# A change to a kernel

A Trainium2 kernel in raw Bass. Each change is traced through the code before it is run; then its result is given, and at the end why.

## The inputs

From the reference program:

~~~python
D_MODEL = 1024
BATCH = 1
SEQ = 512
DEPTH = 2
MIX_WIDTH = D_MODEL
MLA_HEADS = 8
MLA_NOPE_DIM = 64
MLA_ROPE_DIM = 32
MLA_V_DIM = 64
MLA_Q_LORA = 384
MLA_KV_LORA = 256
MLA_WIDTH = MLA_HEADS * MLA_V_DIM
ROPE_THETA = 10000.0
Q_BLOCK = 128
CONV_CH = MIX_WIDTH - MLA_WIDTH
CONV_GROUPS = 8
CONV_K = 31
IN_COLS = MLA_Q_LORA + MLA_KV_LORA + MLA_ROPE_DIM + 2 * CONV_CH
D_FF = 2816
FFN_CONV_K = 3
EPS = 1e-6
DEPTH_2 = 1
HEAD_DIM = 64
N_HEADS = D_MODEL // HEAD_DIM
NSA_HEADS = N_HEADS // 2
SWA_HEADS = N_HEADS - NSA_HEADS
NSA_KV = 2
NSA_GROUP = NSA_HEADS // NSA_KV
SWA_KV = 2
SWA_GROUP = SWA_HEADS // SWA_KV
MIX_WIDTH_2 = (NSA_HEADS + SWA_HEADS) * HEAD_DIM
SWA_WINDOW = 128
NSA_WINDOW = 512
CMP_LEN = 32
CMP_STRIDE = 16
CMP_HIDDEN = 256
SLC_BLOCK = 64
SLC_TOPK = 16
NSA_BRANCHES = 3
BAND_QBLOCK = 128
SLC_QCHUNK = 64
CONV_WIDTH = 3
RMS_EPS = 1e-6
NEG = -1e30
BIG = 1e9
IN_WIDTH = int(sum(IN_SIZES))
IN_SPLITS = [int(v) for v in np.cumsum(IN_SIZES)[:-1]]
def setup_inputs(seed=0):
    out = dict(first_inputs(seed))
    for name, value in second_inputs(seed + 1).items():
        if name != "x":
            out[name + "_2"] = value
    return out
def setup_inputs(seed=0):
    import zlib
    import numpy as np
    out = dict(_drawn_inputs(seed))
    spreads = {}
    factors = {'g_mix': 5.745,
     'g_q': 8.0,
     'g_kv': 8.0,
     'g_conv_ln': 4.236,
     'b_conv_ln': 3.011,
     'g_ffn': 3.615,
     'b_dw_ffn': 2.997,
     'swa_sinks_2': 5.153,
     'conv_b_2': 3.495,
     'b_dw_conv': 3.233}
    for name, (base, spread) in spreads.items():
        noise = np.random.default_rng([zlib.crc32(name.encode()), seed]).standard_normal(out[name].shape)
        drawn = base * np.exp(spread * noise) if base else spread * noise
        out[name] = __import__('jax').numpy.asarray(drawn.astype(out[name].dtype))
    for name, factor in factors.items():
        out[name] = (out[name] * factor).astype(out[name].dtype)
    return out
~~~

## The kernel

This version passes the check below. Parts that the changes do not touch are left out, as marked.

~~~python
import concourse.bass as bass
from concourse import mybir
from contextlib import ExitStack, contextmanager
import numpy as np
P = 128
D, SEQ, DEPTH = 1024, 512, 2
KD = D // P
NT = SEQ // P
EPS = 1e-6
H, NOPE, ROPE, VD = 8, 64, 32, 64
HQ = NOPE + ROPE
QL, KVL = 384, 256
KQ, KKV = QL // P, KVL // P
# ... lines 14 to 18 left out
FF = 2816
KF = FF // P
RAW = 4
SPL = 2
# ... lines 23 to 30 left out
SLABS = S_DN + 4 * KD
GROUPS = SLABS // RAW
# ... lines 33 to 36 left out
Q_O = Q_VAR + KD + 1
Q_DN = Q_O + KD + 1
# ... lines 39 to 56 left out
LCOLS = 384
# ... lines 58 to 61 left out
C2_APRE, C2_APOST, C2_NSA, C2_SWA, C2_FPRE, C2_FPOST, C2_FIN, C2_BFFN = (
# ... lines 63 to 75 left out
S2_DN = S2_UP + 2 * KF
G2 = DEPTH * GROUPS
SC_CMP, SC_SLC, SC_WIN, SC_SWA = range(4)
PAIRS = H2 // 2
UNITS = [(b, c, t) for c in range(PAIRS) for t in range(NT) for b in (SC_SLC, SC_WIN)] + \
    [(SC_SWA, c, t) for c in range(PAIRS) for t in range(NT)]
U_NSA = 2 * PAIRS * NT
# ... lines 83 to 87 left out
K_EYE, K_SWAP, K_DIAG, K_PREV, K_CMP, K_ROWV, K_INVF, K_TURN, K_SIGN, K_COS, K_SIN = (
    0, 128, 256, 384, 512, 512 + NT * NC, 637, 638, 639, 640, 1152)
KCOLS = 1664
class Tally:
    def __init__(self, sem, before, per):
        self.sem, self.before, self.per = sem, before, per
    def at(self, layer, n):
        return layer * self.per + (n + self.before)
class Link:
    def __init__(self, eng, sem):
        self.eng, self.sem, self.base, self.n, self.total = eng, sem, 0, 0, 0
# ... lines 99 to 104 left out
    def loop(self, trips, per):
        outer, before = self.base + self.n, self.total
# ... lines 107 to 111 left out
def build(nc, A, out):
# ... lines 113 to 115 left out
    with ctx:
# ... lines 117 to 121 left out
        H_HI = -(-nc.sbuf_base // 32) * 32
# ... lines 123 to 128 left out
        cols = sb("cols", [P, C2 + LCOLS])
        lc = sb("lc", [P, LCOLS])
        ones = sb("ones", [P, P])
        epsc = sb("epsc", [P, 1])
        r_in = sb("r_in", [P, NT])
        trig = sb("trig", [P, SEQ])
        tz = sb("tz", [P, 4, SEQ])
        ssq = sb("ssq", [P, SEQ])
        sq = sb("sq", [P, SEQ])
        rstd = sb("rstd", [P, 2, SEQ])
        zr = sb("zr", [P, 2, SEQ])
# ... lines 140 to 150 left out
        eye = const[:, K_EYE:K_EYE + P]
# ... lines 152 to 154 left out
        def at(name, shape, off, dt=f32):
            n = int(np.prod(shape[1:])) * 4
            assert off + n <= ARENA, (name, off + n)
            return nc.alloc_sbuf_tensor_at(name, shape, dt, offset=A0 + off)
        KB = 1024
        x_in = at("x_in", [P, NT, D], 0)
        rows = at("rows", [P, 9, P], 16 * KB)
        pos_i = at("pos_i", [P, SEQ], 24 * KB, i32)
        ang = at("ang", [P, SEQ], 26 * KB)
        turns = at("turns", [P, SEQ], 28 * KB)
# ... lines 165 to 171 stand in the diff
        c_lo = at("c_lo", [P, KQ + KKV, SEQ], 20 * KB, f32r)
        pr = at("pr", [P, 3, SEQ], 10 * KB)
        pt = at("pt", [P, 2, SEQ], 20 * KB)
        qT = at("qT", [P, H, SEQ], 30 * KB)
        kT = at("kT", [P, H, SEQ], 46 * KB)
# ... lines 177 to 181 left out
        a_hi = at("a_hi", [P, KF, SEQ], 0, f32r)
        a_lo = at("a_lo", [P, KF, SEQ], 44 * KB, f32r)
# ... lines 184 to 189 left out
        ct_all = at("ct_all", [P, PAIRS, NT, 2, P], 38 * KB)
        yw = at("yw", [P, PAIRS, SEQ], 38 * KB)
        yn = at("yn", [P, PAIRS, SEQ], 74 * KB)
# ... lines 193 to 197 left out
        pt2 = at("pt2", [P, 2, 2 * NT, P], 66 * KB)
        cs = at("cs", [P, 2, H2 * NC], 28 * KB)
        mix = at("mix", [P, KD, SEQ], 68 * KB)
        hid = at("hid", [P, 4, 2 * NC], 84 * KB)
        kcT = at("kcT", [P, 2 * NC], 85 * KB)
# ... lines 203 to 214 stand in the diff
            return Tally(sem(name), before, per)
        hi_ready = tally("hi_ready", 0, SLABS)
        lo_ready = tally("lo_ready", RAW, SLABS)
        slab_used = tally("slab_used", 0, SLABS)
        loaded = [sem(f"loaded{i}") for i in range(3)]
        rows_ready = [sem(f"rows_ready{i}") for i in range(DEPTH + 1)]
# ... lines 221 to 228 left out
        x_done = tally("x_done", KD, 2 * KD)
        ssq_done = tally("ssq_done", 0, Q_DN)
        stat_done = tally("stat_done", 0, 6)
        rstd_done = tally("rstd_done", 0, 5)
# ... lines 233 to 265 left out
        u_lo = tally("u_lo", 0, KC)
        z1_done = tally("z1_done", 0, 2 * KF)
        zr_done = tally("zr_done", 0, 2 * KF)
        z_done = tally("z_done", 4, 2 * KF)
        g_done = tally("g_done", 0, KF)
# ... lines 271 to 276 stand in the diff
        rc_done = tally("rc_done")
        sw_done = tally("sw_done")
        rope_done = tally("rope_done")
        v2_done, gate_done = tally("v2_done"), tally("gate_done")
        w2_ready, sinks_ready = sem("w2_ready"), sem("sinks_ready")
        vg_ready = [sem(f"vg_ready{i}") for i in range(RAW)]
# ... lines 283 to 322 left out
        def split_aps(g, n0):
# ... lines 324 to 327 left out
            if n0 == S_UQ - 1:
                src = lambda a, b: lambda w: w[:, n0 % w.shape[1], 0:KD * P].rearrange("p (k o n) -> p k o n", k=KD, o=1)[
                    :, :, :, a:b].to_broadcast([P, KD, 2, b - a])
                dst = lambda a, b: lambda w: w[:, n0 % w.shape[1], 0:KD * P].rearrange("p (k z h n) -> p k z h n", k=KD, z=2, h=2)[
# ... lines 332 to 334 left out
            if S_UQ <= n0 < S_UKV:
                src = lambda a, b: lambda w: w[:, n0 % w.shape[1], 0:KQ * 2 * HQ].rearrange("p (k h n) -> p k h n", k=KQ, h=2)[:, :, :, a:b]
                dst = lambda o, n, a, b: lambda w: w[:, n0 % w.shape[1], 0:KQ * 2 * P].rearrange("p (k n) -> p k n", k=KQ)[
# ... lines 338 to 344 left out
        def _(sp):
            def load(g, n0, dst, src):
                if n0 not in JOINED or isinstance(g, int):
                    sp.wait_ge(lo_ready.sem, g * RAW + (n0 + (n0 + 1 in JOINED and not isinstance(g, int)) - RAW + 1 + lo_ready.before))
                sp.dma_start(dst, src).then_inc(raw_ready[n0 % RAW], 16)
# ... lines 350 to 357 left out
            sp.dma_start(pos_i[:, :], A["positions"].to_broadcast([P, SEQ])).then_inc(loaded[2], 16)
            sp.dma_start(const[:, :], A["consts"]).then_inc(loaded[0], 16)
            sp.dma_start(x_in[:, :, :], A["x"][0].rearrange("(t p) d -> p t d", p=P)).then_inc(loaded[1], 16)
            sp.wait_ge(fixed_p.sem, 1)
            for b in range(1, DEPTH + 1):
                for dst, src in ROWS[b]:
                    sp.dma_start(dst, src).then_inc(rows_ready[b], 16)
            sp.dma_start(sinks[:, :], A["swa_sinks_2"].to_broadcast([P, H2])).then_inc(sinks_ready, 16)
            with sp.Fori(0, DEPTH) as L:
# ... lines 367 to 387 left out
                with sp.Fori(0, KD // 2) as i:
                    load_down(g + i * 2, S_DN, i, d_dn, L * KF)
            for i, (_, _, c) in enumerate(T_ORDER):
                load(G2, i, slot(i, KD, P), d_in2[:, :, c:c + P])
            for i in range(KD // VG_K):
                to, of = slot(S2_V + i, VG_K, VG), d_in2[:, i * VG_K:(i + 1) * VG_K, :]
                (o0, c0, n0), *more = VG_COLS
                load(G2, S2_V + i, to[:, :, o0:o0 + n0], of[:, :, c0:c0 + n0])
                for o, c, n in more:
                    sp.dma_start(to[:, :, o:o + n], of[:, :, c:c + n]).then_inc(vg_ready[(S2_V + i) % RAW], 16)
            sp.wait_ge(x_done.sem, x_done.at(DEPTH, 0))
            for dst, t in ((w2k[:, :, 0:HD2], 0), (w2k[:, :, HD2:], 0), (w2v[:, :, :], 1)):
                sp.dma_start(dst, A["cmp_w2_2"][0, t].rearrange("(m p) n -> p m n", p=P)).then_inc(w2_ready, 16)
            for t in range(2):
                for q in range(JS // 4):
                    load(G2, S2_CMP + t * (JS // 4) + q, slot(S2_CMP + t * (JS // 4) + q, 4, CHID),
                         A["cmp_w1_2"][0, t].rearrange("(j p) n -> p j n", p=P)[:, 4 * q:4 * q + 4, :])
            for m in range(KD):
                load(G2, S2_O + m, slot(S2_O + m, KD, P), d_out2[:, :, m * P:(m + 1) * P])
            with sp.Fori(0, KF // 2) as i:
# ... lines 408 to 416 stand in the diff
            def mm3(o, w, m, start, stop):
                (wh, wl), (mh, ml) = w, m
                mm(o, wh, mh, start=start, stop=False)
                mm(o, wh, ml, start=False, stop=False)
                return mm(o, wl, mh, start=False, stop=stop)
            def slab_ready(g, n0):
                pe.wait_ge(lo_ready.sem, g * RAW + (n0 + 1 + lo_ready.before))
            def sums(L, n_ready, n_free):
                pe.wait_ge(ssq_done.sem, ssq_done.at(L, n_ready - 1))
                if n_free is not None:
                    pe.wait_ge(rstd_done.sem, rstd_done.at(L, n_free))
                mm(STAT[:, :], ones[:, :], ssq[:, :], start=True, stop=False)
                pe.wait_ge(ssq_done.sem, ssq_done.at(L, n_ready))
                mm(STAT[:, :], ones[:, :], sq[:, :], start=False, stop=True).then_inc(stat_done.sem, 1)
            def sums_ring(n_free, use):
                pe.wait_ge(rstd_done.sem, rstd_done.at(N, n_free))
# ... lines 433 to 444 left out
            for c in range(KD):
                if c >= 4:
                    pe.wait_ge(x_done.sem, c - 3)
                for t in range(NT):
                    last = nc.tensor.transpose(bank[c % 4][:, t * P:(t + 1) * P], x_in[:, t, c * P:(c + 1) * P], eye)
# ... lines 450 to 452 left out
            mm(STAT[:, :], ones[:, :], spread[:, :, :].rearrange("p t n -> p (t n)"), start=True, stop=True).then_inc(stat_done.sem, 1)
            for b in range(1, DEPTH + 1):
                turn_rows(b)
            def up_slab(g, L, i, s, s0, order, k0, between=None):
                slab_ready(g, s0 + s)
                pe.wait_ge(z_done.sem, z_done.at(L, i * 4 + (s - 3)))
                w = parts(s0 + s, KD, P)
                for n, k in enumerate(order):
                    if k0 is not None:
                        pe.wait_ge(op_lo.sem, op_lo.at(L, k0 + n + 1))
                    last = mm3(bank[s][:, :], (w[0][:, k, :], w[1][:, k, :]), (h_hi[:, k, :], h_lo[:, k, :]),
                               n == 0, n == KD - 1)
                last.then_inc(slab_used.sem, 1)
# ... lines 466 to 472 stand in the diff
                    if s % 4 == 0:
                        pe.wait_ge(x_done.sem, x_done.at(L, i * 2 + (xn + m - 1)))
                    kk = sum(DN_K[:s % 4])
                    pe.wait_ge(al_done.sem, al_done.at(L, kk + DN_K[s % 4]))
                    w = parts(s0 + s, DN_K[s % 4], P)
                    for k in range(DN_K[s % 4]):
# ... lines 479 to 484 stand in the diff
                    slab_ready(g, S_IN + i)
                    if i >= 7:
                        was, wj = IN_ORDER[i - 7]
                        if was in "ag":
                            pe.wait_ge(u_done.sem, u_done.at(L, wj + 1))
# ... lines 490 to 497 left out
                    last.then_inc(slab_used.sem, 1)
                    if i == I_CQ:
                        sums(L, Q_CQ, 1)
                    if i == I_CKV:
                        sums(L, Q_CKV, 2)
                pe.wait_ge(c_copy.sem, c_copy.at(L, KQ + KKV))
                for j in range(H // 2):
# ... lines 505 to 517 left out
                    last.then_inc(slab_used.sem, 1)
# ... lines 519 to 521 left out
                for i in range(H // 2):
# ... lines 523 to 529 left out
                    last.then_inc(kp_done.sem if i < H // 2 - 1 else slab_used.sem, 1)
# ... lines 531 to 546 left out
                for t in range(NT):
                    tok = slice(t * P, (t + 1) * P)
# ... lines 549 to 553 left out
                    last.then_inc(vp_done.sem if t < NT - 1 else slab_used.sem, 1)
# ... lines 555 to 662 left out
            for i in range(KD // VG_K):
                slab_ready(G2, S2_V + i)
                w = parts(S2_V + i, VG_K, VG)
                for t in range(NT):
                    tok = slice(t * P, (t + 1) * P)
# ... lines 668 to 764 left out
            def values2(u):
# ... lines 766 to 770 left out
                tok = slice(t * P, (t + 1) * P)
# ... lines 772 to 778 left out
                if b == SC_SWA and t == 0:
                    pe.wait_ge(y_done.sem, y_done.at(N, max(PAIRS - 1, PAIRS + c)))
# ... lines 781 to 807 left out
            for m in range(2):
                out_part(m, PAIRS, KD).then_inc(slab_used.sem, 1)
            for m in range(2, KD):
                slab_ready(G2, S2_O + m)
                pe.wait_ge(mix_done.sem, m - 1)
                out_part(m, 0, KD).then_inc(slab_used.sem, 1)
            sums(N, 2 * (PAIRS + 1) + KD + 1, 4)
            pe.wait_ge(rstd_done.sem, rstd_done.at(N, 5))
            w = [parts(S2_UP + s, KD, P) for s in range(2)]
            for s in range(2):
                slab_ready(G2, S2_UP + s)
                pe.wait_ge(z_done.sem, z_done.at(N, s - 3))
            for k in range(KD):
                pe.wait_ge(xsq_done.sem, KD + k + 1)
                last = mm(STAT[:, :], ones[:, :], xsq[:, k % 4, :], start=k == 0, stop=k == KD - 1)
                last.then_inc(xsq_used.sem if k < KD - 1 else stat_done.sem, 1)
                pe.wait_ge(op_lo.sem, op_lo.at(N, 2 * KD + k + 1))
                for s in range(2):
                    last = mm3(bank[s][:, :], (w[s][0][:, k, :], w[s][1][:, k, :]), (h_hi[:, k, :], h_lo[:, k, :]),
                               k == 0, k == KD - 1)
                    if k == KD - 1:
                        last.then_inc(slab_used.sem, 1)
            for s in range(2, 4):
# ... lines 831 to 849 stand in the diff
            link = Link(act, act_link)
            act.wait_ge(fixed_p.sem, 1)
            for dst, src in ROWS[0]:
                act.dma_start(dst, src).then_inc(rows_ready[0], 16)
            def split(L, g, n0):
                act.wait_ge(raw_ready[n0 % RAW], (g + (n0 // RAW + 1)) * 16)
                if isinstance(g, int) and g == G2 and S2_V <= n0 < S2_CMP:
                    act.wait_ge(vg_ready[n0 % RAW], 16 * (len(VG_COLS) - 1))
                if not isinstance(g, int) and S_UKV <= n0 < S_O:
                    act.wait_ge(ukv_ready[n0 - S_UKV], (L + 1) * 16)
                if n0 >= SPL:
                    act.wait_ge(slab_used.sem, g * RAW + (n0 - SPL + 1))
                for dst, src in split_aps(g, n0):
                    last = A_(dst(w_hi), src(raw), ACT.Copy)
                last.then_inc(hi_ready.sem, 1)
            def log_exp_table():
                nc.scalar.preload_act_table_set("natural_log_exp_and_others")
            def inv_root(L, n_stat, n, width, table=False):
                if table:
                    log_exp_table()
                act.wait_ge(stat_done.sem, stat_done.at(L, n_stat))
                link(A_(rstd[:, n % 2, :], STAT[:, :], ACT.Ln, bias=epsc[:, :], scale=1.0 / width))
                A_(rstd[:, n % 2, :], rstd[:, n % 2, :], ACT.Exp, scale=-0.5).then_inc(rstd_done.sem, 1)
            def op_high(L, n, dst, c):
                act.wait_ge(op_f.sem, op_f.at(L, n + 1))
                A_(dst, tz[:, c % 4, :], ACT.Copy).then_inc(op_hi.sem, 1)
            def col_rows(b, n_turn):
                act.wait_ge(setup_t.sem, n_turn)
                A_(cols[:, b * LCOLS:(b + 1) * LCOLS], bank[4 + b][:, 0:LCOLS], ACT.Copy).then_inc(cols_done.sem, 1)
# ... lines 879 to 885 left out
            for t in range(NT):
                if t >= 1:
                    act.wait_ge(in_done.sem, t)
                A_(sq_in[:, :], x_in[:, t, :], ACT.Square, accum_out=r_in[:, t:t + 1]).then_inc(in_done.sem, 1)
            act.wait_ge(in_done.sem, NT)
            link(A_(r_in[:, :], r_in[:, :], ACT.Ln, bias=epsc[:, :], scale=1.0 / D))
            A_(r_in[:, :], r_in[:, :], ACT.Exp, scale=-0.5).then_inc(in_done.sem, 1)
# ... lines 893 to 897 left out
            A_(lc[:, :], cols[:, 0:LCOLS], ACT.Copy).then_inc(lc_done.sem, 1)
            def up(g, L, i, s0, c_w1, c_b, fn):
                for j in range(2):
                    for s in (2 * j, 2 * j + 1):
                        split(L, g, s0 + s + SPL)
                        act.wait_ge(zr_done.sem, zr_done.at(L, i * 4 + (s + 1)))
# ... lines 904 to 906 left out
                        A_(tz[:, s, :], zr[:, s % 2, :], ACT.Identity, bias=c_b(ch), scale=c_w1(ch)).then_inc(z1_done.sem, 1)
                    act.wait_ge(z_done.sem, z_done.at(L, i * 4 + (2 * j + 1)))
                    A_(tz[:, 2 * j, :], tz[:, 2 * j, :], fn).then_inc(g_done.sem, 1)
                    act.wait_ge(af_done.sem, af_done.at(L, i * 2 + (j + 1)))
                    A_(a_hi[:, bass.ds(i * 2 + j, 1), :], tz[:, 2 * j + 1:2 * j + 2, :], ACT.Copy).then_inc(ah_done.sem, 1)
            with link.loop(DEPTH, 5) as L:
# ... lines 913 to 915 left out
                for i, (kind, j) in enumerate(IN_ORDER):
                    split(L, g, S_IN + i + SPL)
                    if kind in "gc":
                        act.wait_ge(slab_used.sem, g * RAW + (S_IN + i + 1))
                    if kind == "g":
# ... lines 921 to 923 left out
                        A_(tz[:, j % 2, :], bank[i % 7][:, :], ACT.Sigmoid).then_inc(sig_done.sem, 1)
                        if j == KC - 1:
                            log_exp_table()
                    if kind == "c":
                        A_(craw[:, j, :], bank[i % 7][:, :], ACT.Copy).then_inc(c_copy.sem, 1)
# ... lines 929 to 939 left out
                for j in range(H // 2):
                    split(L, g, S_UQ + j + SPL)
                    act.wait_ge(slab_used.sem, g * RAW + (S_UQ + j + 1))
# ... lines 943 to 1014 left out
                A_(lc[:, :], cols[:, bass.ds((L + 1) * LCOLS, LCOLS)], ACT.Copy).then_inc(lc_done.sem, 1)
                inv_root(L, 7, 0, D, table=True)
            N = DEPTH
            def squares_ring(nx, use, high=None):
                for c in range(KD):
                    act.wait_ge(x_done.sem, x_done.at(N, nx + c + 1))
                    if c >= 4:
                        act.wait_ge(xsq_used.sem, use * (KD - 1) + c - 3)
                    A_(xsq[:, c % 4, :], x[:, c, :], ACT.Square).then_inc(xsq_done.sem, 1)
# ... lines 1024 to 1029 left out
            def step2(n0):
                split(N, G2, n0 + SPL)
                act.wait_ge(slab_used.sem, G2 * RAW + n0 + 1)
            for i, (kind, j, _) in enumerate(T_ORDER):
# ... lines 1034 to 1036 left out
                dst = vc_raw[:, :] if kind == "vc" else tz[:, (i - 1) % 2, :]
                A_(dst, bank[i % 4][:, :], ACT.Copy, scale=HD2 ** -0.5 if kind[0] == "q" else 1.0).then_inc(rc_done.sem, 1)
                if i in (4, 5):
                    t = i - 4
                    act.wait_ge(xe_f.sem, t + 1)
                    A_(xe_hi[:, t, :, :], xe[:, t, :, :], ACT.Copy).then_inc(xe_h.sem, 1)
            for i in range(KD // VG_K):
                step2(S2_V + i)
            for t in range(NT):
                A_(v2[:, t, 0:2 * P], bank[t][:, 0:2 * P], ACT.Copy).then_inc(v2_done.sem, 1)
                A_(v2[:, t, 2 * P:3 * P], bank[t][:, 2 * P + NG:VG], ACT.Copy).then_inc(v2_done.sem, 1)
# ... lines 1048 to 1054 left out
            for t in range(2):
                act.wait_ge(hid_t.sem, t + 1)
                for m in range(2):
                    A_(hid[:, 2 * t + m, :], bank[2 + t][:, m * 64:m * 64 + 2 * NC], ACT.Copy).then_inc(hid_done.sem, 1)
            act.wait_ge(kv_mm.sem, 1)
            A_(kcT[:, :], bank[4][:, 0:2 * NC], ACT.Copy).then_inc(kv_done.sem, 1)
            act.wait_ge(kv_mm.sem, 2)
            A_(vcn[0:NC, :], bank[5][0:NC, 0:KV2 * HD2], ACT.Copy).then_inc(kv_done.sem, 1)
            for t in range(NT + 1):
                if t < NT:
                    act.wait_ge(cs_sub.sem, t + 1)
                    A_(cs[:, t % 2, :], cs[:, t % 2, :], ACT.Exp).then_inc(cs_exp.sem, 1)
                if t >= 1:
                    for e in range(2):
                        act.wait_ge(ct_mm.sem, 2 * (t - 1) + e + 1)
                        A_(ct_all[0:NC, 2 * e:2 * e + 2, t - 1, :, :],
                           CT_B[e][0:NC, :].rearrange("p (c e n) -> p c e n", c=2, e=2), ACT.Copy).then_inc(ct_done.sem, 1)
            for s in range(len(UNITS) + 2):
# ... lines 1073 to 1082 left out
                if s >= 2:
# ... lines 1084 to 1088 left out
                    for j in range(0, n, 2):
# ... lines 1090 to 1092 left out
                        A_(pt2[:, u % 2, 2 * j:2 * j + w, :], bank[4 + hv % 2][:, 0:w * P].rearrange("p (k n) -> p k n", n=P),
                           ACT.Copy).then_inc(pt_done.sem, 1)
                if s == U_NSA + 6:
                    inv_root(N, 3, 0, H2 * HD2)
                if 0 <= s - (U_NSA + 7) < PAIRS:
                    c = s - (U_NSA + 7)
                    op_high(N, KD + c, h_hi[:, c, :], c)
            inv_root(N, 4, 1, H2 * HD2)
            for c in range(PAIRS):
                op_high(N, KD + PAIRS + c, h_hi[:, PAIRS + c, :], c)
            for m in range(KD):
                step2(S2_O + m)
                A_(mix[:, m, :], bank[m % 2][:, :], ACT.Copy).then_inc(mix_done.sem, 1)
            inv_root(N, 5, 0, D)
            squares_ring(KD, 1, 2 * KD)
            inv_root(N, 6, 0, D)
            nc.scalar.preload_act_table(ACT.Gelu_apprx_tanh)
            with act.Fori(0, KF // 2) as i:
                up(i + G2, N, i, S2_UP, lambda ch: cols[:, bass.ds(ch + C2_W2, 1)],
                   lambda ch: cols[:, bass.ds(ch + C2_BFFN, 1)], ACT.Gelu_apprx_tanh)
# ... lines 1113 to 1125 stand in the diff
            link = Link(dve, dve_link)
            def col(c):
                return lc[:, c:c + 1]
            def split(g, n0):
                dve.wait_ge(hi_ready.sem, g * RAW + (n0 + 1))
                for dst, src in split_aps(g, n0):
                    last = v.tensor_tensor(dst(w_lo), src(raw), dst(w_hi).bitcast(f32), ALU.subtract)
                last.then_inc(lo_ready.sem, 1)
            def op_gen(L, n0, count, src, gcol, rn, hi, lo, before=None):
                for c in range(count + 1):
                    if c < count:
                        if before:
                            before(c)
                        if c >= 4:
                            dve.wait_ge(op_lo.sem, op_lo.at(L, n0 + c - 3))
                        v.scalar_tensor_tensor(tz[:, c % 4, :], src[:, c, :], gcol(c), rstd[:, rn(c), :],
                                               ALU.mult, ALU.mult).then_inc(op_f.sem, 1)
# ... lines 1143 to 1146 left out
            for n in range(RAW):
                v.memset(tz[:, n, :], 0.0).then_inc(lo_ready.sem, 1)
# ... lines 1149 to 1157 left out
            v.tensor_copy(eye_b[:, :], eye).then_inc(fixed.sem, 1)
# ... lines 1159 to 1173 left out
            for c in range(KD):
                dve.wait_ge(setup_t.sem, 1 + c + 1)
                v.tensor_copy(x[:, c, :], bank[c % 4][:, :]).then_inc(x_done.sem, 1)
            dve.wait_ge(in_done.sem, NT + 1)
            v.tensor_tensor(spread[:, :, :], eye.rearrange("p (o n) -> p o n", o=1).to_broadcast([P, NT, P]),
                            r_in[:, :].rearrange("p (t o) -> p t o", o=1).to_broadcast([P, NT, P]), ALU.mult).then_inc(spread_done.sem, 1)
# ... lines 1180 to 1182 left out
            v.tensor_scalar(trig[:, :], trig[:, :], const[:, K_SIGN:K_SIGN + 1], None, ALU.mult).then_inc(trig_done.sem, 1)
            dve.wait_ge(trig_done.sem, 1)
            dve.wait_ge(stat_done.sem, 1)
            v.tensor_copy(rstd[:, 0, :], STAT[:, :]).then_inc(rstd_done.sem, 1)
            def up(g, L, i, s0, shifts, tap, n_root):
                for j in range(2):
                    for s in (2 * j, 2 * j + 1):
                        dve.wait_ge(slab_used.sem, g * RAW + (s0 + s + 1))
                        if s == 0:
                            dve.wait_ge(rstd_done.sem, rstd_done.at(L, n_root))
                        v.tensor_tensor(zr[:, s % 2, :], bank[s][:, :], rstd[:, 0, :], ALU.mult).then_inc(zr_done.sem, 1)
                        split(g, s0 + s + SPL)
                        dve.wait_ge(z1_done.sem, z1_done.at(L, i * 4 + (s + 1)))
                        ch = i * 2 + (j + (s % 2) * KF)
                        for n, sh in enumerate(shifts):
                            a, b = max(0, -sh), SEQ - max(0, sh)
                            ins = v.scalar_tensor_tensor(tz[:, s, a:b], zr[:, s % 2, a + sh:b + sh], tap(n, ch), tz[:, s, a:b],
                                                         ALU.mult, ALU.add)
                            if n == 0:
                                link(ins)
# ... lines 1203 to 1206 left out
                    v.tensor_tensor(tz[:, 2 * j + 1, :], tz[:, 2 * j, :], tz[:, 2 * j + 1, :], ALU.mult).then_inc(af_done.sem, 1)
                    dve.wait_ge(ah_done.sem, ah_done.at(L, i * 2 + (j + 1)))
                    v.tensor_tensor(a_lo[:, bass.ds(i * 2 + j, 1), :], tz[:, 2 * j + 1:2 * j + 2, :],
                                    a_hi[:, bass.ds(i * 2 + j, 1), :].bitcast(f32), ALU.subtract).then_inc(al_done.sem, 1)
            def down2(g, i, splits):
                for s in range(8):
# ... lines 1213 to 1221 stand in the diff
                dve.wait_ge(rstd_done.sem, rstd_done.at(L, 1))
                v.memset(u_pad[:, :, 0:PAD], 0.0)
                v.memset(u_pad[:, :, PAD + SEQ:], 0.0)
                op_gen(L, 0, KD, x, lambda c: col(C_GMIX + c), lambda c: 0, h_hi, h_lo)
                taps = [0]
                def conv(n, upto=KC * TAPS):
                    for idx in range(taps[0], min(taps[0] + n, upto)):
# ... lines 1229 to 1231 left out
                        if k == 0:
                            dve.wait_ge(u_done.sem, u_done.at(L, c + 1))
                            ins = v.tensor_scalar(cacc[:, c, :], src, wc, col(C_BCONV + c), ALU.mult, ALU.add)
                        else:
                            dve.wait_ge(tap_done.sem, tap_done.at(L, TAP_ORDER.index((c, k - 1)) + 1))
                            ins = v.scalar_tensor_tensor(cacc[:, c, :], src, wc, cacc[:, c, :], ALU.mult, ALU.add)
                        ins.then_inc(tap_done.sem, 1)
                    taps[0] = min(taps[0] + n, max(upto, taps[0]))
                for i, (kind, j) in enumerate(IN_ORDER):
                    split(g, S_IN + i + SPL)
                    if kind == "g":
                        dve.wait_ge(sig_done.sem, sig_done.at(L, j + 1))
                        v.tensor_tensor(u_pad[:, j, PAD:PAD + SEQ], bank[(i - 1) % 7][:, :], tz[:, j % 2, :],
                                        ALU.mult).then_inc(u_done.sem, 1)
                    if kind == "r":
                        dve.wait_ge(slab_used.sem, g * RAW + (S_IN + i + 1))
# ... lines 1248 to 1250 left out
                        v.tensor_tensor(kT[64:96, 0, :], tz[0:32, 2, :], tz[0:32, 3, :], ALU.add).then_inc(kr_done.sem, 1)
                    if i == I_CQ + 1:
                        dve.wait_ge(rstd_done.sem, rstd_done.at(L, 2))
# ... lines 1254 to 1256 left out
                    elif i == I_CKV + 2:
                        dve.wait_ge(rstd_done.sem, rstd_done.at(L, 3))
# ... lines 1259 to 1264 left out
                for j in range(H // 2):
                    split(g, S_UQ + j + SPL)
                    dve.wait_ge(slab_used.sem, g * RAW + (S_UQ + j + 1))
# ... lines 1268 to 1270 left out
                    for e in range(2):
                        r = slice(e * ROPE, (e + 1) * ROPE)
                        v.tensor_tensor(qT[64:96, 2 * j + e, :], tz[r, 2, :], tz[r, 3, :], ALU.add).then_inc(qr_done.sem, 1)
                    dve.wait_ge(qr_done.sem, qr_done.at(L, 2 * (j + 1)))
                split(g, S_UKV + SPL)
                def attend(s):
# ... lines 1277 to 1287 left out
                    if 4 <= s < ST + 4:
# ... lines 1289 to 1292 left out
                        v.tensor_scalar(y[:, t, h * VD:(h + 1) * VD], O_B[q % 2][:, 0:VD], rinv[:, q % 4:q % 4 + 1], None,
                                        ALU.mult).then_inc(y_done.sem, 1)
# ... lines 1295 to 1309 left out
                for c in range(KC):
                    v.scalar_tensor_tensor(cacc[:, c, :], STAT[:, :], -1.0 / CCH, cacc[:, c, :], ALU.mult, ALU.add).then_inc(cen_done.sem, 1)
# ... lines 1312 to 1314 left out
                dve.wait_ge(rstd_done.sem, rstd_done.at(L, 4))
                for c in range(KC):
                    v.scalar_tensor_tensor(cacc[:, c, :], cacc[:, c, :], col(C_GLN + c), rstd[:, 1, :],
                                           ALU.mult, ALU.mult).then_inc(ln_done.sem, 1)
                for c in range(KC):
                    dve.wait_ge(u_hi.sem, u_hi.at(L, c + 1))
                    v.tensor_tensor(uq[:, c, 1, :], tz[:, c, :], uq[:, c, 0, :].bitcast(f32), ALU.subtract).then_inc(u_lo.sem, 1)
# ... lines 1322 to 1420 left out
            def cmp_back(t):
# ... lines 1422 to 1430 left out
                v.tensor_tensor(sc, sc, coef[:, e].rearrange("p (h o) -> p h o", o=1).to_broadcast([P, H2, NC]),
                                ALU.mult).then_inc(coef_done.sem, 1)
# ... lines 1433 to 1438 left out
            def evict(c):
                if c < PAIRS:
                    last_unit, src, dst = 2 * NT * (c + 1) - 1, bank[6 + c % 2], yn[:, c, :]
                else:
                    last_unit, src, dst = U_NSA + NT * (c - PAIRS + 1) - 1, bank[6], yw[:, c - PAIRS, :]
                dve.wait_ge(o_done.sem, o_done.at(N, last_unit + 1))
                v.tensor_copy(dst, src[:, :]).then_inc(y_done.sem, 1)
            def op_first(n, src, gcol, rn, slot):
                v.scalar_tensor_tensor(tz[:, slot, :], src, cols[:, gcol:gcol + 1], rstd[:, rn, :],
                                       ALU.mult, ALU.mult).then_inc(op_f.sem, 1)
            def op_low(n, c, slot):
                dve.wait_ge(op_hi.sem, op_hi.at(N, n + 1))
                v.tensor_tensor(h_lo[:, c, :], tz[:, slot, :], h_hi[:, c, :].bitcast(f32), ALU.subtract).then_inc(op_lo.sem, 1)
            for s in range(len(UNITS) + 4):
# ... lines 1453 to 1463 left out
                if 1 <= s <= len(UNITS):
# ... lines 1465 to 1470 left out
                    link(v.reciprocal(ri, rsum[:, st:st + 2]))
                    if b != SC_SWA:
                        g0 = t * NG + 6 * c + (1 if b == SC_SLC else 2)
                        link(v.tensor_tensor(ri, ri, gates[:, g0:g0 + 4:3], ALU.mult))
                    for e in range(2):
                        o = pr2[:, u % 3, e, 0:n]
                        v.tensor_scalar(o, o, rinv[:, st + e:st + e + 1], None, ALU.mult).then_inc(r_done.sem, 1)
                c = s - (U_NSA + 7)
                if 0 <= c <= PAIRS:
                    if c == 0:
                        dve.wait_ge(rstd_done.sem, rstd_done.at(N, 3))
                    if c < PAIRS:
                        op_first(KD + c, yn[:, c, :], C2_NSA + c, 0, c)
                    if c >= 1:
                        op_low(KD + c - 1, c - 1, c - 1)
            dve.wait_ge(rstd_done.sem, rstd_done.at(N, 4))
            dve.wait_ge(op_lo.sem, op_lo.at(N, KD + PAIRS))
            op_gen(N, KD + PAIRS, PAIRS, yw, lambda c: cols[:, C2_SWA + c:C2_SWA + c + 1], lambda c: 1,
# ... lines 1489 to 1504 stand in the diff
                    if i >= 2:
                        dve.wait_ge(x_done.sem, x_done.at(N, KD + i - 1))
                    v.scalar_tensor_tensor(tz[:, i % 2, :], mix[:, i, :], cols[:, C2_APOST + i:C2_APOST + i + 1], rstd[:, 0, :],
                                           ALU.mult, ALU.mult).then_inc(op2.sem, 1)
                    op2.before += 1
                if 1 <= i <= KD:
                    dve.wait_ge(op2.sem, op2.before - (i < KD))
                    v.tensor_tensor(x[:, i - 1, :], x[:, i - 1, :], tz[:, (i - 1) % 2, :], ALU.add).then_inc(x_done.sem, 1)
                if i >= 3:
                    c = i - 3
                    dve.wait_ge(op_hi.sem, op_hi.at(N, 2 * KD + c + 1))
                    v.tensor_tensor(h_lo[:, c, :], tz[:, 2 + c % 2, :], h_hi[:, c, :].bitcast(f32), ALU.subtract).then_inc(op_lo.sem, 1)
                if 2 <= i <= KD + 1:
                    c = i - 2
                    dve.wait_ge(x_done.sem, x_done.at(N, KD + c + 1))
                    if c >= 2:
                        dve.wait_ge(op_lo.sem, op_lo.at(N, 2 * KD + c - 1))
                    v.tensor_scalar(tz[:, 2 + c % 2, :], x[:, c, :], cols[:, C2_FPRE + c:C2_FPRE + c + 1], None,
                                    ALU.mult).then_inc(op_f.sem, 1)
            with link.loop(KF // 2, 4) as i:
                up(i + G2, N, i, S2_UP, (-2, -1), lambda n, ch: cols[:, bass.ds(ch + (C2_W0, C2_W1)[n], 1)], 6)
# ... lines 1526 to 1533 stand in the diff
            link = Link(pool, pool_link)
            p.memset(rows[:, :, :], 0.0).then_inc(fixed_p.sem, 1)
            def zero(L, stat):
                if stat is not None:
                    pool.wait_ge(stat_done.sem, stat_done.at(L, stat))
                one = ones[:, 0:1].to_broadcast([P, SEQ])
                p.tensor_tensor(ssq[:, :], one, one, ALU.subtract).then_inc(ssq_done.sem, 1)
            def square(chunk, n):
                pool.wait_ge(ssq_done.sem, n)
                link(p.tensor_tensor(sq[:, :], chunk, chunk, ALU.mult))
                p.tensor_tensor(ssq[:, :], ssq[:, :], sq[:, :], ALU.add).then_inc(ssq_done.sem, 1)
            def square_last(chunk, n):
                pool.wait_ge(ssq_done.sem, n)
                p.tensor_tensor(sq[:, :], chunk, chunk, ALU.mult).then_inc(ssq_done.sem, 1)
            def squares(L, n0, count, chunk, ready, stat):
                zero(L, stat)
# ... lines 1550 to 1565 stand in the diff
                squares(L, Q_CKV - KKV, KKV, lambda c: craw[:, KQ + c, :],
                        lambda c: pool.wait_ge(c_copy.sem, c_copy.at(L, KQ + c + 1)), 2)
                squares(L, Q_VAR - KC, KC, lambda c: cacc[:, c, :],
# ... lines 1569 to 1582 stand in the diff
        "cmp_w2_2", "swa_sinks_2", "ffn_pre_norm_2", "ffn_post_norm_2", "w_up_2", "conv_w_2", "conv_b_2",
        "w_down_2"]
def constants():
    k = np.zeros((P, KCOLS), np.float32)
    r = np.arange(P)
    k[:, K_EYE:K_EYE + P] = np.eye(P)
# ... lines 1589 to 1620 left out
~~~

## The check

Each version is built for the chip and then run in the instruction-level simulator with its race detector on. The run must end, and the outputs must be finite and agree with the reference within bounds. A version can fail by a data race, a semaphore race, a deadlock, NaN or inf, wrong values, a read of memory that it has not written, or a refusal by the build. The simulator fills memory that was never written with NaN and refuses most reads of bytes that still belong to an earlier tile.

## Change 1, to the kernel above

~~~diff
--- before.py
+++ after.py
@@ -165,7 +165,6 @@
         sq_in = at("sq_in", [P, D], 30 * KB)
         spread = at("spread", [P, NT, P], 34 * KB)
         xsq = at("xsq", [P, 4, SEQ], 54 * KB)
-        x_out = at("x_out", [P, NT, D], 0)
         craw = at("craw", [P, KQ + KKV, SEQ], 0)
         y = at("y", [P, NT, H * VD], 0)
         c_hi = at("c_hi", [P, KQ + KKV, SEQ], 10 * KB, f32r)
@@ -203,12 +202,15 @@
         vcn = at("vcn", [P, KV2 * HD2], 85 * KB + 512)
         w2k = at("w2k", [P, 2, 2 * HD2], 86 * KB)
         w2v = at("w2v", [P, 2, HD2], 87 * KB)
-        mixf = nc.alloc_sbuf_tensor_at("mixf", [P, KD, SEQ], f32, offset=H_HI)
+        mixg = nc.alloc_sbuf_tensor_at("mixg", [P, KD, SEQ], f32, offset=H_HI)
+        x_out = nc.alloc_sbuf_tensor_at("x_out", [P, NT, D], f32, offset=H_HI + KD * SEQ * 4)
         bank = [ctx.enter_context(nc.psum_tensor(f"bank{i}", [P, SEQ], f32)) for i in range(8)]
         STAT = bank[7]
         C_B, CT_B = ((bank[4], bank[5]), (bank[2], bank[3])), (bank[6], bank[7])
         S2_B = ((bank[0], bank[1]), (bank[2], bank[3]))
         S_B, T_B, O_B, Y_B = (bank[4], bank[5]), (bank[6], bank[0]), (bank[1], bank[2]), bank[3]
+        OUT_B = ((0, 1), (2, 3), (4, 6), (0, 1))
+        OUT_T = ((1, 4), (2, 5), (3, 6), (7, 8))
         UQ_B, K_B, V_B = ((0, 1), (2, 3), (4, 5), (0, 6)), (4, 2), (0, 1, 3, 6)
         raw_ready = [sem(f"raw_ready{i}") for i in range(RAW)]
         def tally(name, before=0, per=0):
@@ -271,6 +273,8 @@
         af_done = tally("af_done", 0, KF)
         ah_done = tally("ah_done", 0, KF)
         al_done = tally("al_done", 2, KF)
+        xt_t, xt_done = tally("xt_t"), tally("xt_done")
+        mixg_done, last_sq, col_stat, col_root = tally("mixg_done"), tally("last_sq"), tally("col_stat"), tally("col_root")
         out_t = tally("out_t")
         out_c = tally("out_c")
         stored = sem("stored")
@@ -408,9 +412,11 @@
                 load_up(i + G2, S2_UP, i, d_up2, 0)
             with sp.Fori(0, KD // 2) as i:
                 load_down(i * 2 + G2, S2_DN, i, d_dn2, 0)
-            sp.wait_ge(out_c.sem, 2 * NT)
-            sp.dma_start(out[0].rearrange("(t p) d -> p t d", p=P), x_out[:, :, :]).then_inc(stored, 16)
-            sp.wait_ge(stored, 16)
+            for t in range(NT):
+                for b in range(2):
+                    sp.wait_ge(out_c.sem, 2 * t + b + 1)
+                    sp.dma_start(out[0, t * P:(t + 1) * P, b * SEQ:(b + 1) * SEQ], x_out[:, t, b * SEQ:(b + 1) * SEQ]).then_inc(stored, 16)
+            sp.wait_ge(stored, 2 * NT * 16)
         @block.tensor
         def _(pe):
             mm = nc.tensor.matmul
@@ -466,7 +472,7 @@
             def up(g, L, i, s0, order):
                 for s in range(4):
                     up_slab(g, L, i, s, s0, order, None)
-            def down(g, L, i, s0, xn):
+            def down(g, L, i, s0, xn, behind=None):
                 for s in range(8):
                     m = s // 4
                     slab_ready(g, s0 + s)
@@ -479,6 +485,8 @@
                         last = mm3(bank[4 + m][:, :], (w[0][:, k, :], w[1][:, k, :]),
                                    (a_hi[:, kk + k, :], a_lo[:, kk + k, :]), kk + k == 0, kk + k == KF - 1)
                     last.then_inc(slab_used.sem, 1)
+                    if behind:
+                        behind(s)
             with pe.Fori(0, DEPTH) as L:
                 g = L * GROUPS
                 for i, (kind, j) in enumerate(IN_ORDER):
@@ -831,19 +839,44 @@
                 up_slab(G2, N, 0, s, S2_UP, range(KD), None)
             with pe.Fori(1, KF // 2) as i:
                 up(i + G2, N, i, S2_UP, range(KD))
-            with pe.Fori(0, KD // 2) as i:
+            with pe.Fori(0, KD // 2 - 1) as i:
                 down(i * 2 + G2, N, i, S2_DN, 2 * KD)
-            sums(N, 2 * (PAIRS + 1) + 2 * (KD + 1), 6)
+            def turn_x(n):
+                t, b = divmod(n, 2)
+                if n >= 4:
+                    pe.wait_ge(xt_done.sem, n - 3)
+                for c in range(4):
+                    last = nc.tensor.transpose(bank[n % 4][:, c * P:(c + 1) * P], x[:, 4 * b + c, t * P:(t + 1) * P], eye)
+                last.then_inc(xt_t.sem, 1)
+            pe.wait_ge(x_done.sem, x_done.at(N, 2 * KD))
+            pe.wait_ge(zr_done.sem, zr_done.at(N, 2 * KF))
+            down(G2 + KD - 2, N, KD // 2 - 1, S2_DN, 2 * KD, lambda s: turn_x(s))
+            pe.wait_ge(xt_done.sem, 2 * NT)
+            def turn_mix(t, c):
+                return nc.tensor.transpose(bank[OUT_B[t][c // 4]][:, c % 4 * P:(c % 4 + 1) * P], mixg[:, c, t * P:(t + 1) * P], eye)
+            pe.wait_ge(mixg_done.sem, KD - 1)
+            pe.wait_ge(x_done.sem, x_done.at(N, 3 * KD - 1))
+            for t in range(NT - 1):
+                for c in range(KD - 1):
+                    last = turn_mix(t, c)
+                    if c == 3:
+                        last.then_inc(out_t.sem, 1)
+            pe.wait_ge(ssq_done.sem, ssq_done.at(N, 2 * (PAIRS + 1) + 2 * (KD + 1) - 1))
+            pe.wait_ge(rstd_done.sem, rstd_done.at(N, 6))
+            pe.wait_ge(last_sq.sem, 1)
             for t in range(NT):
-                for c in range(KD):
-                    if t == 0:
-                        pe.wait_ge(x_done.sem, x_done.at(DEPTH, 3 * KD + c + 1))
-                    if c % 4 == 0 and t >= 1:
-                        pe.wait_ge(out_c.sem, 2 * (t - 1) + c // 4 + 1)
-                    last = nc.tensor.transpose(bank[c // 4][:, (c % 4) * P:(c % 4 + 1) * P],
-                                               x[:, c, t * P:(t + 1) * P], eye)
-                    if c % 4 == 3:
-                        last.then_inc(out_t.sem, 1)
+                tok = slice(t * P, (t + 1) * P)
+                mm(STAT[:, t:t + 1], ssq[:, tok], ones[:, 0:1], start=True, stop=False)
+                last = mm(STAT[:, t:t + 1], tz[:, 3, tok], ones[:, 0:1], start=False, stop=True)
+            last.then_inc(col_stat.sem, 1)
+            pe.wait_ge(mixg_done.sem, KD)
+            for t in range(NT - 1):
+                turn_mix(t, KD - 1).then_inc(out_t.sem, 1)
+            pe.wait_ge(out_c.sem, 2)
+            for c in range(KD):
+                last = turn_mix(NT - 1, c)
+                if c % 4 == 3:
+                    last.then_inc(out_t.sem, 1)
         @block.scalar
         def _(act):
             A_ = nc.scalar.activation
@@ -1113,13 +1146,17 @@
             with act.Fori(0, KD // 2 - 1) as i:
                 for s in range(8):
                     split(N, i * 2 + G2, S2_DN + s + SPL)
-            for s in range(8 - SPL):
-                split(N, G2 + KD - 2, S2_DN + s + SPL)
-            inv_root(N, 7, 0, D, table=True)
-            for t in range(NT):
-                for b in range(2):
-                    act.wait_ge(out_t.sem, 2 * t + b + 1)
-                    A_(x_out[:, t, b * SEQ:(b + 1) * SEQ], bank[b][:, :], ACT.Copy).then_inc(out_c.sem, 1)
+            for s in range(8):
+                if s < 8 - SPL:
+                    split(N, G2 + KD - 2, S2_DN + s + SPL)
+                act.wait_ge(xt_t.sem, s + 1)
+                A_(x_out[:, s // 2, s % 2 * SEQ:(s % 2 + 1) * SEQ], bank[s % 4][:, :], ACT.Copy).then_inc(xt_done.sem, 1)
+            log_exp_table()
+            act.wait_ge(slab_used.sem, G2 * RAW + S2_DN + 4 * KD)
+            A_(tz[:, 3, :], bank[5][:, :], ACT.Square).then_inc(last_sq.sem, 1)
+            act.wait_ge(col_stat.sem, 1)
+            link(A_(r_in[:, :], STAT[:, 0:NT], ACT.Ln, bias=epsc[:, :], scale=1.0 / D))
+            A_(r_in[:, :], r_in[:, :], ACT.Exp, scale=-0.5).then_inc(col_root.sem, 1)
         @block.vector
         def _(dve):
             v = nc.vector
@@ -1213,9 +1250,13 @@
                     if s < splits:
                         split(g, S2_DN + s + SPL)
                     if s % 4 == 3:
+                        m = s // 4
                         dve.wait_ge(slab_used.sem, g * RAW + (S2_DN + s + 1))
-                        dst = mixf[:, bass.ds(i * 2 + s // 4, 1), :].rearrange("p a n -> p (a n)")
-                        v.tensor_copy(dst, bank[4 + s // 4][:, :]).then_inc(x_done.sem, 1)
+                        dst = mixg[:, bass.ds(i * 2 + m, 1), :].rearrange("p a n -> p (a n)")
+                        v.tensor_scalar(dst, bank[4 + m][:, :], cols[:, bass.ds(i * 2 + (m + C2_FPOST), 1)], None, ALU.mult)\
+                            .then_inc(mixg_done.sem, 1)
+                        dve.wait_ge(ssq_done.sem, ssq_done.at(N, i * 2 + (2 * (PAIRS + 1) + KD + 1 + m)))
+                        v.tensor_copy(zr[:, m, :], bank[4 + m][:, :]).then_inc(x_done.sem, 1)
             with link.loop(DEPTH, 1 + H // 2 + 2 * KF) as L:
                 g = L * GROUPS
                 dve.wait_ge(lc_done.sem, lc_done.at(L, 1))
@@ -1489,16 +1530,6 @@
                    h_hi[:, PAIRS:, :], h_lo[:, PAIRS:, :])
             for m in range(KD):
                 split(G2, S2_O + m + SPL)
-            def add_normed(src, gcol, nx):
-                for c in range(KD + 1):
-                    if c < KD:
-                        v.scalar_tensor_tensor(tz[:, c % 2, :], src[:, c, :], cols[:, gcol + c:gcol + c + 1], rstd[:, 0, :],
-                                               ALU.mult, ALU.mult).then_inc(op2.sem, 1)
-                        op2.before += 1
-                    if c >= 1:
-                        dve.wait_ge(op2.sem, op2.before - (c < KD))
-                        v.tensor_tensor(x[:, c - 1, :], x[:, c - 1, :], tz[:, (c - 1) % 2, :], ALU.add).then_inc(x_done.sem, 1)
-                        dve.wait_ge(x_done.sem, x_done.at(N, nx + c))
             dve.wait_ge(rstd_done.sem, rstd_done.at(N, 5))
             for i in range(KD + 3):
                 if i < KD:
@@ -1526,8 +1557,12 @@
             with dve.Fori(0, KD // 2 - 1) as i:
                 down2(i * 2 + G2, i, 8)
             down2(G2 + KD - 2, KD // 2 - 1, 8 - SPL)
-            dve.wait_ge(rstd_done.sem, rstd_done.at(N, 7))
-            add_normed(mixf, C2_FPOST, 3 * KD)
+            dve.wait_ge(col_root.sem, 1)
+            for t in range(NT):
+                for b in range(2):
+                    dve.wait_ge(out_t.sem, OUT_T[t][b])
+                    o = x_out[:, t, b * SEQ:(b + 1) * SEQ]
+                    v.scalar_tensor_tensor(o, bank[OUT_B[t][b]][:, :], r_in[:, t:t + 1], o, ALU.mult, ALU.add).then_inc(out_c.sem, 1)
         @block.gpsimd
         def _(pool):
             p = nc.gpsimd
@@ -1550,16 +1585,15 @@
                 for c in range(count):
                     ready(c)
                     (square if c < count - 1 else square_last)(chunk(c), ssq_done.at(L, n0 + c))
-            def squares_down(L, src, stat, n0, nx):
+            def squares_down(L, chunk, stat, n0, nx, last):
                 zero(L, stat)
                 with link.loop(KD // 2 - 1, 2) as i:
                     for m in range(2):
                         pool.wait_ge(x_done.sem, x_done.at(L, i * 2 + (nx + m + 1)))
-                        square(src[:, bass.ds(i * 2 + m, 1), :].rearrange("p a n -> p (a n)"),
-                               ssq_done.at(L, i * 2 + (n0 + m)))
-                for c in range(KD - 2, KD):
+                        square(chunk(i, m), ssq_done.at(L, i * 2 + (n0 + m)))
+                for c in range(KD - 2, KD - (not last)):
                     pool.wait_ge(x_done.sem, x_done.at(L, nx + c + 1))
-                    (square if c < KD - 1 else square_last)(src[:, c, :], ssq_done.at(L, n0 + c))
+                    (square if c < KD - 1 else square_last)(chunk(KD // 2 - 1, c % 2), ssq_done.at(L, n0 + c))
             pool.wait_ge(fixed.sem, 1)
             with link.loop(DEPTH, KQ + KKV + KC + 2 * KD - 5) as L:
                 squares(L, Q_CQ - KQ, KQ, lambda c: craw[:, c, :], lambda c: pool.wait_ge(c_copy.sem, c_copy.at(L, c + 1)), 1)
@@ -1569,14 +1603,14 @@
                         lambda c: pool.wait_ge(cen_done.sem, cen_done.at(L, c + 1)), 3)
                 squares(L, Q_O - KD, KD, lambda c: x[:, O_ORDER[c], :],
                         lambda c: pool.wait_ge(x_done.sem, x_done.at(L, c + 1)), 5)
-                squares_down(L, x, 6, Q_DN - KD, KD)
+                squares_down(L, lambda i, m: x[:, bass.ds(i * 2 + m, 1), :].rearrange("p a n -> p (a n)"), 6, Q_DN - KD, KD, True)
             N = DEPTH
             squares(N, 1, PAIRS, lambda c: yn[:, c, :], lambda c: pool.wait_ge(y_done.sem, y_done.at(N, c + 1)), 1)
             squares(N, PAIRS + 2, PAIRS, lambda c: yw[:, c, :],
                     lambda c: pool.wait_ge(y_done.sem, y_done.at(N, PAIRS + c + 1)), 3)
             n_mix = 2 * (PAIRS + 1)
             squares(N, n_mix + 1, KD, lambda c: mix[:, c, :], lambda c: pool.wait_ge(mix_done.sem, c + 1), 4)
-            squares_down(N, mixf, 5, n_mix + KD + 2, 2 * KD)
+            squares_down(N, lambda i, m: zr[:, m, :], 5, n_mix + KD + 2, 2 * KD, False)
 _INS = ["x", "positions", "g_mix", "w_in", "g_q", "w_uq", "g_kv", "w_ukv", "w_dw_conv", "b_dw_conv", "g_conv_ln",
         "b_conv_ln", "w_o", "g_ffn", "w_up", "w_dw_ffn", "b_dw_ffn", "w_down", "g_final", "w_in_2", "w_out_2",
         "attn_pre_norm_2", "attn_post_norm_2", "nsa_out_norm_2", "swa_out_norm_2", "cmp_pos_2", "cmp_w1_2",
~~~

### Trace

1. The hunks in order.
 - `x_out` leaves arena offset 0. It and `mixg` (formerly `mixf`) now sit at H_HI + 16 KiB and H_HI.
 - Tables `OUT_B` and `OUT_T` are added, with tallies `xt_t`, `xt_done`, `mixg_done`, `last_sq`, `col_stat`, `col_root`.
 - SP stores eight [128, 512] pieces, one per `out_c`.
 - PE `down` gains `behind`. The last down trip is peeled and carries eight groups of x transposes into banks 0-3. Mix transposes go to banks 0,1,2,3,4,6, and statistics go to STAT columns.
 - ACT copies x transposes into `x_out`, squares bank 5 into `tz[:,3]`, and makes `r_in`.
 - DVE writes `mixg` (scaled) and `zr` (raw) in `down2`. `add_normed` goes and a final fused multiply-add comes.
 - Pool squares `zr[:, m]` for seven chunks instead of eight of `mixf`.

2. Memory. `x_out` takes 4*1024*4 = 16384 bytes and `mixg` 8*512*4 = 16384, so they abut. The declarations at H_HI are left out; `mixf` was there before, and the name H_HI points at `h_hi` with a 16 KiB neighbour. Could ACT write `x_out` over bytes PE still reads as `h_lo`? ACT first waits `xt_t >= 1`. That comes from a transpose issued after every up matmul, and the Trainium skill's TensorE page says matmuls complete in program order. `mixg` is written after a down slab's `slab_used`, also later than all up matmuls.

3. Banks 0-3 for `turn_x`. Their last readers are the DVE `zr` multiplies. PE waits `zr_done.at(N, 2 * KF)`, and the up loop's last increment is i*4+s+1 = 4*10+4 = 44 = 2*KF. Reuse at n=4 waits `xt_done >= 1`, the copy of bank 0; n=7 waits 4, the copy of bank 3. `x` is final: adds end at `x_done.at(N, 2*KD)`, which is waited, and `add_normed`, the only later writer, is removed.

4. Deadlock in the peeled trip? ACT at s=0 splits slab 2 (needs slab 0 used), then waits `xt_t >= 1`, which follows PE slab 0. Slabs 0 and 1 were split in the preceding trip. At s=5 ACT splits slab 7; at s=6 and 7 it only copies. PE slab s+1 needs the split ACT made at iteration s-1. PE `turn_x(4)` needs `xt_done >= 1`, long given. No cycle there.

5. Pool counts. `zero` brings `ssq_done` to n0 = n_mix+KD+2, and square c brings n0+c+1. DVE, before overwriting `zr[:, m]` with chunk c, waits n_mix+KD+1+c, which is n0+c-1: square c-2 is done.
 - c=0 waits n_mix+KD+1, before the zeroing, and the slot holds no chunk yet.
 - c=1 waits for the zeroing, gated on stat 5 as before.
 - c=7 waits for square 5.
 Pool square c waits `x_done` 2*KD+c+1, given by the copy. There is no mutual wait. The loop has 2 links per trip, matching `link.loop(KD // 2 - 1, 2)`. With `last` False the tail runs c=6 only, a full `square`, giving n0+7 = n_mix+17. PE waits n_mix+2*9-1 = n_mix+17.

6. Is `zr` free of up readers at c=0? ACT's Identity reads are covered by DVE's `z1_done` waits, and the taps, on DVE itself, by DVE's own `z_done` waits ahead of the write. Closed.

7. Banks 4 and 5. PE's slab 0 or 4 of trip i waits `x_done` at 2i+2*KD+m-1, the preceding chunk of that bank. That increment rides on the second DVE read, behind the `mixg` read in a strict FIFO. Afterwards PE puts t=2 into bank 4: `x_done.at(N, 3*KD-1)` is chunk 6 and `mixg_done >= 7` is its other read. Bank 5 is not written again.

8. Bank 5 has two readers for chunk 7. ACT waits `slab_used` at G2*RAW+S2_DN+32, then squares `bank[5]`. DVE waits G2*4+24+S2_DN+8, the same value, then reads `bank[4 + m]` with m=1. Nothing orders them. The Trainium skill's PSUM page says two engines reading one bank and quadrant at once also collide on hardware. As memory accesses these are two reads, so no data hazard exists. Whether the simulator reports simultaneous reads is not shown. This stays open as a risk.

9. `tz[:, 3, :]` under ACT's Square: its last readers are the `a_hi` copy (ACT) and the `a_lo` subtract (DVE, `al_done`). PE waited `al_done` before the slabs that precede ACT's wait. PE reads it after `last_sq`.

10. STAT. PE waits `rstd_done.at(N, 6)`, the last reader. Each `mm(STAT[:, t:t+1], ssq[:, tok], ones[:, 0:1])` yields [128 tokens, 1], summed over partitions, then adds chunk 7's squares. Groups open and close one at a time; the next `start=True` clears bits, not data. So `r_in[:, t]` holds the token root. fp32 operands from SBUF and fp32 output are legal. The old `r_in` reader, `spread`, finished in setup. Ln to Exp in place has a `link`, one as in the removed `inv_root`; `log_exp_table()` precedes it.

11. `out_t`. For t=0..2, c==3 gives 1,2,3 and c=7 gives 4,5,6; t=3 gives 7,8. `OUT_T` reads (1,4),(2,5),(3,6),(7,8), as needed. Banks 0 and 1 are rewritten for t=3 after `out_c >= 2`, DVE's two t=0 reads. While PE writes column block 7 into banks 1, 3, 6, DVE can read bank 0 only, then bank 1 after `out_t >= 4`. For t=1, bank 2 has all its writes done and bank 3 waits 5. Bank 6's earlier DVE eviction precedes many joined waits. Each transpose fills its own 128 columns.

12. Arithmetic. `mixg` = mix*g per feature partition, transposed to tokens, then times `r_in[:, t]` plus x: x + g*mix*r. The squares use raw mix. This equals the old `add_normed` followed by the transpose. DVE takes one PSUM and one SBUF tensor, which is legal. Its read of `x_out` follows ACT through `xt_done >= 8` on PE and then `out_t`.

13. Output DMA. SP waits `out_c` 1 through 8 in DVE order, and the pieces match. Only the full 8*16 = 128 of `stored` is awaited, so the shared semaphore is read at its total.

14. Forecast. Counts, slot reuse and values all close. The riskiest new access is the unordered pair of reads of bank 5; it closes as a data hazard because `bank[5]` has no writer after `slab_used`, but a checker of concurrent bank reads could object. The next risk is the unseen layout behind H_HI + 16 KiB. A pass is most likely, with a bank conflict as the main alternative.

Verdict before the run: it passes the check (chance of passing: 77 in 100).

### Result

The version failed with a data race.

~~~text
PsumBankConflict: PSUM bank conflict (core 0): Activation READ(bank5) and the earlier DVE READ(bank5) both use PSUM bank 5, partitions 0-31, and nothing orders them: the earlier instruction is DVE instruction #2017 and engine Activation is only synchronized with DVE instructions through #2015.
Prior Instruction I-9957 : DVE TensorCopy wait:S[ssq_done]>=86 out=[dt.float32@zr_set+512:[[1024, 128], [1, 512]]] in=[dt.float32@bank5_set:[[512, 128], [1, 512]]]  update:S[x_done]++1
Current Instruction I-7227 : ACT Activation wait:S[slab_used]>=317 out=[dt.float32@tz_set+1536:[[2048, 128], [1, 512]]] in=[dt.float32@bank5_set:[[512, 128], [1, 512]], 0, 1, 0] func=ActivationFunctionType.Square  update:S[last_sq]++1
~~~

## Trying a fix

Step 8 found this pair and wrongly closed it as harmless reads. DVE #2017 is the `zr` copy of chunk 7, with `ssq_done` at 86 and out `zr_set+512`. ACT's Square waits only `slab_used` at 317, which follows PE's writes but neither DVE read. It needs that copy's `x_done`.

~~~diff
--- before.py
+++ after.py
@@ -1154,4 +1154,5 @@
             log_exp_table()
             act.wait_ge(slab_used.sem, G2 * RAW + S2_DN + 4 * KD)
+            act.wait_ge(x_done.sem, x_done.at(N, 3 * KD))
             A_(tz[:, 3, :], bank[5][:, :], ACT.Square).then_inc(last_sq.sem, 1)
             act.wait_ge(col_stat.sem, 1)
~~~

The copy of chunk 7 raises `x_done` to 2*16 + 24 + 8 = 64, the new wait's count, and stands behind the `mixg` read in DVE's queue, so both reads precede the Square. That copy needs Pool's square 5 and slab splits that ACT has already made, nothing after the Square, so no cycle forms. The remaining risk is a later fault in the final transposes or statistics that the first error hid; their bank waits recount cleanly. Chance of passing: 89 in 100.

The patched version passed the check.

The run confirms that the added `x_done` wait closes the conflict; the patched version was not run on a chip. It cures the fault, since both DVE reads of chunk 7 now end before the Square. It gives up the Square's overlap with those reads, and the Square also waits behind Pool's square 5. The older `slab_used` wait above it is now implied. The cause says that step 8 "wrongly closed it"; step 8 rejected only a data hazard and wrote "This stays open as a risk", and step 14 closed it as a data hazard.

## Why change 1 failed

The deciding rule is in the message and on the Trainium skill's PSUM page: two engines on one bank and quadrant must be ordered, reads against reads included. Before the change DVE's copy into `mixf` was the only read of chunk 7 in bank 5, and Pool squared that SBUF copy.

A chip would be harmed where the reads overlap: the page measured ScalarE-read with VectorE-read raising `PSUM_COLLISION` on 20 of 20 executes, mostly with wrong data. This kernel on a chip: not run.

The trace in hindsight. Step 8 named the exact pair and recounted the equal wait values, then wrote "As memory accesses these are two reads, so no data hazard exists". It left open whether the simulator reports two reads. The page it cited includes reads against reads, so the unordered pair was already a fault by the chip's rule, and the first run shows that the simulator reports it.

Step 14 closed the pair because "`bank[5]` has no writer after `slab_used`", although a writer is not needed. It also ranked a certain lack of order as a mere risk. Both waits are printed, and both are met by the same PE increment.

Step 7 considered bank 5 only against PE writes, which is correct but leaves out the second reader. The patched version's pass agrees with the recounts in steps 4, 5 and 11.

To carry over. When a change gives one PSUM bank and quadrant a second reader on another engine, find the semaphore that puts one read after the other. Two waits on the same producer value order neither, and the lack of a writer does not excuse the pair.
